# A change to a kernel

A Trainium2 kernel in raw Bass. Each change is traced through the code before it is run; then its result is given, and at the end why.

## The inputs

From the reference program:

~~~python
D_MODEL = 1024
BATCH = 1
SEQ = 1024
DEPTH = 2
N_A = max(1, DEPTH // 2)
N_B = DEPTH - N_A
D_CONV = D_MODEL
CONV_K = 3
N_HEADS = 16
HEAD_DIM = D_MODEL // N_HEADS
D_ATTN = N_HEADS * HEAD_DIM
Q_BLOCK = 128
EPS = 1e-6
DEPTH_2 = 1
HEAD_DIM_2 = 64
SWA_HEADS = 8
SWA_KV_HEADS = 2
SWA_GROUP = SWA_HEADS // SWA_KV_HEADS
WINDOW = 128
DIFF_HEADS = 4
DIFF_VDIM = 2 * HEAD_DIM_2
BLOCK = 128
D_FF = 2816
CONV_WIDTH = 3
RMS_EPS = 1e-6
NEG_INF = -1e30
SWA_Q = SWA_HEADS * HEAD_DIM_2
SWA_KV = SWA_KV_HEADS * HEAD_DIM_2
DIFF_QK = DIFF_HEADS * 2 * HEAD_DIM_2
DIFF_V = DIFF_HEADS * DIFF_VDIM
IN_COLS = SWA_Q + 2 * SWA_KV + 2 * DIFF_QK + DIFF_V + 2 * D_MODEL
_drawn_inputs = setup_inputs
def setup_inputs(seed=0):
    out = dict(first_inputs(seed))
    for name, value in second_inputs(seed + 1).items():
        if name != "x":
            out[name + "_2"] = value
    return out
def setup_inputs(seed=0):
    import zlib
    import numpy as np
    out = dict(_drawn_inputs(seed))
    spreads = {}
    factors = {'a_mod_b': 3.803,
     'a_norm_g': 3.612,
     'kv_mod_b': 8.0,
     'kv_norm_g': 8.0,
     'b_mod_b': 8.0,
     'b_norm_g': 8.0,
     'final_norm_g': 2.803,
     'norm1_g_2': 8.0,
     'swa_sinks_2': 200.0,
     'diff_subln_g_2': 45.981,
     'norm2_g_2': 8.0,
     'conv_b_2': 25.121,
     'final_g_2': 22.742}
    for name, (base, spread) in spreads.items():
        noise = np.random.default_rng([zlib.crc32(name.encode()), seed]).standard_normal(out[name].shape)
        drawn = base * np.exp(spread * noise) if base else spread * noise
        out[name] = __import__('jax').numpy.asarray(drawn.astype(out[name].dtype))
    for name, factor in factors.items():
        out[name] = (out[name] * factor).astype(out[name].dtype)
    return out
~~~

## The kernel

This version passes the check below. Parts that the changes do not touch are left out, as marked.

~~~python
from contextlib import ExitStack
import numpy as np
import concourse.bass as bass
from concourse import mybir
F32 = mybir.dt.float32
F32R = mybir.dt.float32r
ALU = mybir.AluOpType
ACT = mybir.ActivationFunctionType
AX_X = mybir.AxisListType.X
P = 128
T = 1024
D = 1024
KC = D // P
HALF = T // 2
# ... lines 15 to 64 left out
U_KV = U_AOUT + 2 * KC
U_QZ = U_KV + 2 * KC
# ... lines 67 to 96 left out
P1, P2, P6, P5, P7, P4, P3 = range(7)
# ... lines 98 to 128 left out
SWA_STEPS = 2 * SWA_HEADS
# ... lines 130 to 185 left out
        before = [used[b] for b in takes if used[b] is not None]
# ... lines 187 to 193 left out
def program(nc, a, out, known):
    names = {}
    ctx = ExitStack()
    with ctx:
# ... lines 198 to 200 left out
        KIB = 1024
        AT_X, AT_A, AT_B = base, base + 32 * KIB, base + 96 * KIB
        AT_W = base + 160 * KIB
        AT_M = AT_W + 24 * KIB
        AT_C = AT_M + 20 * KIB
        def at(name, offset, shape, dt=F32):
            return nc.alloc_sbuf_tensor_at(name, [P] + shape, dt, offset=offset)
        X = at("X", AT_X, [KC, T])
        opA = at("opA", AT_A, [2, KC, T], F32R)
# ... lines 210 to 218 left out
        small = at("small", AT_C + 2560, [100])
# ... lines 220 to 230 left out
        hn = at("hn", AT_M + 8 * KIB, [2, HALF])
# ... lines 232 to 309 left out
        def hn_of(n, x):
            if n in ("n1", "n2"):
                hf, j = divmod(x, KC)
                return opBf[:, 0, j, HALF:T] if hf else opBf[:, j // QK, j % QK, 0:HALF]
            return hn[:, x % 2, :]
# ... lines 315 to 379 left out
        pe_done, act_done, dve_done, pool_done = sem("pe_done"), sem("act_done"), sem("dve_done"), sem("pool_done")
# ... lines 381 to 406 left out
        def now(s):
            return total.get(id(s), 0)
        def step(s, *name, by=1):
# ... lines 410 to 415 stand in the diff
            return dve_done if u in SPLIT_BY_DVE else pool_done
        def reader(u):
# ... lines 418 to 421 left out
            on_act = (range(U_KV + KC, U_QZ), range(U_QZ + KC, U_BOUT), range(U_IN2 + 13, U_BRANCH))
# ... lines 423 to 434 left out
        LAMS, SUBG, NSINK, MX, RS, RI, QS = 37, 38, 39, 47, 63, 79, 95
# ... lines 436 to 448 left out
        def second_loads(sp):
# ... lines 450 to 455 left out
            def diff_keys(q):
                j, m = diff_map(q)
                slot = key_slot(q)
                if q == 1:
                    sp.wait_ge(pe_done, at("seven", U_IN2, LAST_IN2, P3))
# ... lines 461 to 468 left out
            def swa_keys_values(g):
                if g:
                    sp.wait_ge(pe_done, at("seven", U_IN2, LAST_IN2, P3))
# ... lines 472 to 506 left out
            sp.wait_ge(pe_done, at("seven", U_IN2, LAST_IN2, P7))
            sp.wait_ge(dve_done, at("seven_w", U_IN2, LAST_IN2, P3))
# ... lines 509 to 515 left out
            sp.wait_ge(pe_done, at("seven", U_IN2, LAST_IN2, P3))
# ... lines 517 to 577 left out
        def stick_pe(pe):
            def scores(n):
# ... lines 580 to 587 left out
                for k0 in range(0, (i + 1) * P, HALF):
# ... lines 589 to 591 left out
                    last = k0 + width == (i + 1) * P
# ... lines 593 to 790 left out
        def stick_act(act):
            for n in range(STICK_ITEMS + OUT_LAG + 1):
# ... lines 793 to 805 left out
                if 0 <= m < STICK_ITEMS:
                    for p in range(stick_item(m)[1] // NQ + 1):
# ... lines 808 to 814 left out
                        act.activation(dst, src, ACT.Copy).then_inc(act_done, 1)
                        step(act_done, "stick_hi", c)
        def second_act(act):
            act.preload_act_table_set("natural_log_exp_and_others")
            def exps(x):
                n, hf = divmod(x, 2)
                act.wait_ge(dve_done, at("sec_p", x, 0))
                for b in range(NQ):
                    c = x % 4 * 4 + b
                    p = prob[x % PROBS][:, b * 2 * P:(b + 1) * 2 * P]
                    act.activation(p, p, ACT.Exp, bias=small[:, MX + c:MX + c + 1], scale=-2.0 ** -(n + 1),
                                   accum_out=small[:, RS + c:RS + c + 1]).then_inc(act_done, 1)
                    step(act_done, "sec_e", x, 0)
                c = x % 4 * 4
                act.activation(small[:, RI + c:RI + c + 4], small[:, MX + c:MX + c + 4],
                               ACT.Exp, bias=small[:, SINK + n:SINK + n + 1]).then_inc(act_done, 1)
                step(act_done, "sec_e", x, 0)
            def rows_exp(x):
# ... lines 833 to 835 left out
                for m in (1, 0):
# ... lines 837 to 839 left out
                    act.activation(p, p, ACT.Exp, bias=small[:, MX + c:MX + c + 1], scale=-1.0,
                                   accum_out=small[:, RS + c:RS + c + 1]).then_inc(act_done, 1)
                    step(act_done, "sec_e", x, m)
            def copies(x):
                for p in range(second_pieces(x)):
# ... lines 845 to 849 left out
                    act.activation(copy_slot(x, p), PS[:, turn_bank(c), 0:piece_width(x, p)], ACT.Copy).then_inc(act_done, 1)
                    step(act_done, "sec_aT", x, p)
            def swa_high(x):
# ... lines 853 to 855 left out
                act.activation(opA[:, 0, j, hf * HALF:(hf + 1) * HALF], PS[:, 6 + hf, :], ACT.Copy).then_inc(act_done, 1)
                step(act_done, "swa_hi", j, hf)
            def square(h):
                x = items_of(h)[-1]
                act.wait_ge(pe_done, at("sec_pv", x, second_pieces(x) - 1))
                if h == LAST_HALF:
                    act.wait_ge(dve_done, at("sec_n", STEPS - PAIRS))
                elif h:
                    act.wait_ge(dve_done, at("sec_o", h - 1))
                act.activation(half_tile(h)[:, 0, :], PS[:, 6 + h % 2, :], ACT.Square).then_inc(act_done, 1)
                step(act_done, "sec_sq", h)
# ... lines 867 to 876 left out
            def diff_high(h):
                j, hf = divmod(h, 2)
                act.wait_ge(dve_done, at("sec_o", h))
                act.activation(opA[:, 0, 4 + j, hf * HALF:(hf + 1) * HALF], half_tile(h)[:, 1, :], ACT.Copy).then_inc(act_done, 1)
# ... lines 881 to 924 left out
        def second_dve(dve):
            def swa_probs(x):
                n, hf = divmod(x, 2)
                m = small[:, MX + x % 4 * 4:MX + x % 4 * 4 + 4]
# ... lines 929 to 932 left out
                else:
                    dve.wait_ge(pool_done, at("seven_sum", U_IN2, LAST_IN2, P3))
                    for row in range(2):
                        dve.wait_ge(act_done, at("in2_used", in2_unit(LAST_IN2, row)))
                for b in range(NQ):
                    k = slice(b * 2 * P, (b + 1) * 2 * P)
                    dve.tensor_tensor_reduce(out=prob[x % PROBS][:, k], in0=bias[:, hf, k],
                                             in1=banks(2 * (x % 2))[:, k], scale=1.0,
# ... lines 941 to 946 stand in the diff
            def diff_probs(x):
# ... lines 948 to 954 left out
                for m in (1, 0):
# ... lines 956 to 972 left out
                    dve.tensor_tensor_reduce(out=pair[(x - SWA_STEPS) % PAIRS][m][:, 0:w], in0=bias[:, 0, T - w:],
                                             in1=PS[:].rearrange("p b t -> p (b t)")[:, bank * HALF:bank * HALF + w],
                                             scale=1.0, scalar=-MASKED * 1e3, op0=ALU.add, op1=ALU.min,
                                             accum_out=small[:, c:c + 1]).then_inc(dve_done, 1)
# ... lines 977 to 993 stand in the diff
                    step(dve_done, "sec_n", x)
            def combine_reciprocal(x):
                c = x % 4 * 4
                dve.wait_ge(act_done, at("sec_e", x, 0))
                dve.reciprocal(small[:, RI + c + 1:RI + c + 2], small[:, RS + c + 1:RS + c + 2]).then_inc(dve_done, 1)
                step(dve_done, "sec_r", x)
            def combine(x):
                c, w = x % 4 * 4, (diff_item(x)[1] + 1) * P
                r, f = small[:, RI + c + 1:RI + c + 2], small[:, RI + c:RI + c + 1]
                p0, p1 = (pair[(x - SWA_STEPS) % PAIRS][m][:, 0:w] for m in range(2))
                dve.wait_ge(dve_done, at("sec_r", x))
                dve.scalar_tensor_tensor(out=f, in0=r, scalar=small[:, LAMS:LAMS + 1], in1=small[:, RS + c:RS + c + 1],
# ... lines 1006 to 1008 left out
                dve.scalar_tensor_tensor(out=p0, in0=p1, scalar=f, in1=p0, op0=ALU.mult, op1=ALU.add).then_inc(dve_done, 1)
                step(dve_done, "sec_n", x)
            def swa_low(x):
# ... lines 1012 to 1014 left out
                dve.tensor_tensor(opA[:, 1, j, t], PS[:, 6 + hf, :], opA[:, 0, j, t].bitcast(F32),
# ... lines 1016 to 1044 left out
        def _(sp):
# ... lines 1046 to 1073 left out
            sp.dma_start(small[:, SINK:SINK + 8], a["swa_sinks_2"].to_broadcast([P, 8])).then_inc(vec_in[1], 16)
# ... lines 1075 to 1077 left out
            def mod_loads(pieces):
                for n in pieces:
# ... lines 1080 to 1088 left out
                    if n == EARLY_PIECES:
                        sp.wait_ge(pe_done, at("v_T", U_QZ - 1))
# ... lines 1091 to 1118 left out
            def reload_half_spilled(q, j):
                for hf in range(2):
                    sp.wait_ge(x_half[hf], at("x_half", q, hf))
                if q == U_FFN:
                    sp.wait_ge(pe_done, at("seven", q, SEVENS[q] - 1, P3))
# ... lines 1124 to 1255 left out
        def _(pool):
# ... lines 1257 to 1277 left out
            def split(u):
                s = u % 2
                chunks = UNITS[u][3]
                raw, hi, lo = w_raw[:, s, 0:chunks], w_hi[:, s, 0:chunks], w_lo[:, s, 0:chunks]
                if u in OPENING:
                    raw, hi, lo = blocks(u)
# ... lines 1284 to 1289 left out
                if u in APART:
                    raw, hi, lo = blocks(u)
# ... lines 1292 to 1303 left out
                pool.tensor_copy(hi, raw).then_inc(pool_done, 1)
                step(pool_done)
                pool.wait_ge(pool_done, now(pool_done))
                pool.tensor_tensor(lo, raw, hi.bitcast(F32), ALU.subtract).then_inc(pool_done, 1)
                step(pool_done, "split", u)
            def stick_consts():
                pool.wait_ge(x_out, at("x_out", 0))
                pool.wait_ge(pe_done, at("v_T", U_QZ - 1))
# ... lines 1312 to 1334 left out
            def stick_pool():
                def finish(j, hf):
# ... lines 1337 to 1340 left out
                    pool.tensor_copy(opA[:, 0, j, t], s_o[:, hf, :]).then_inc(pool_done, 1)
# ... lines 1342 to 1358 left out
            def second_pool():
                far = -MASKED * 512
                for hf in range(2):
                    w = bias[:, hf, :].rearrange("p (b k) -> p b k", b=NQ)
                    pool.wait_ge(pe_done, at("seven", U_IN2, LAST_IN2 - 1, P7))
# ... lines 1364 to 1379 left out
                for g in range(2):
                    if g:
                        pool.wait_ge(pe_done, at("seven", U_IN2, LAST_IN2, P3))
                    else:
                        pool.wait_ge(pe_done, at("seven", U_IN2, LAST_IN2, P5))
                        pool.wait_ge(dve_done, at("seven_w", U_IN2, LAST_IN2, P3))
# ... lines 1386 to 1400 left out
                def own_scale(x):
# ... lines 1402 to 1404 left out
                    pool.wait_ge(act_done, at("sec_e", x, 0))
# ... lines 1406 to 1408 left out
                def square_eps(h):
# ... lines 1410 to 1412 left out
                    pool.tensor_tensor(squares_of, squares_of,
                                       diff_diag[:, NQ * (h % 2):NQ * (h % 2) + NQ, :], ALU.add).then_inc(pool_done, 1)
                    step(pool_done, "sec_sq_eps", h)
                def low(h):
# ... lines 1417 to 1420 left out
                    pool.tensor_tensor(opA[:, 1, 4 + j, t], half_tile(h)[:, 1, :], opA[:, 0, 4 + j, t].bitcast(F32),
# ... lines 1422 to 1443 left out
            def weight_sums(q, i):
                a11, a12, a21, a22 = (seven_raw(i, r, k) for r in range(2) for k in range(2))
                for which, in0, in1, op in ((P5, a21, a22, ALU.add), (P6, seven_sum(P5), a11, ALU.subtract),
                                            (P7, a11, a21, ALU.subtract), (P3, a12, seven_sum(P6), ALU.subtract)):
                    pool.wait_ge(seven_in[i % 2], at("seven_in", q, i))
                    if i:
                        pool.wait_ge(dve_done, at("seven_w", q, i - 1, which))
# ... lines 1451 to 1457 stand in the diff
                if u == U_BOUT:
# ... lines 1459 to 1470 left out
        def _(pe):
# ... lines 1472 to 1483 left out
            def unit(u, op_in, ready=None, turned=None, norms=()):
# ... lines 1485 to 1490 left out
                if u == APART[2]:
                    pe.wait_ge(act_done, at("v_hi", U_QZ - 1))
# ... lines 1493 to 1598 left out
            def down(hf, g, n):
# ... lines 1600 to 1604 left out
                if hf == 1 and g == 0:
                    pe.wait_ge(dve_done, at("x_new", "fin2", n - 2, 1) if n >= 2 else at("x_new", "fin2", n * 2 + 5, 0))
# ... lines 1607 to 1626 left out
            def column_sums(hf):
                pe.wait_ge(dve_done, at("sq_add", "fin2", KC - 1, hf))
# ... lines 1629 to 1633 left out
            def turn_row(tb):
                pe.wait_ge(dve_done, at("x_new", "fin2", KC - 1, tb // NQ))
# ... lines 1636 to 1721 left out
            for n in range(KC):
# ... lines 1723 to 1728 left out
                for hf in range(2):
                    rhs = lambda part, k: opA[:, part, k, hf * HALF:(hf + 1) * HALF]
# ... lines 1731 to 1735 left out
            quad(U_FFN, opA, "n2", ("n2",))
# ... lines 1737 to 1754 left out
        def _(act):
            def act_norm(n, hf):
# ... lines 1757 to 1763 stand in the diff
                    act.wait_ge(act_done, now(act_done))
                    act.activation(M[3][:, t], M[3][:, t], ACT.Exp, scale=-0.5).then_inc(act_done, 1)
# ... lines 1766 to 1772 stand in the diff
                    act.wait_ge(act_done, now(act_done))
                    act.activation(M[1][:, t], M[1][:, t], ACT.Exp, scale=-0.5).then_inc(act_done, 1)
                    step(act_done, "rstd", n, hf)
            def act_v(u, x):
# ... lines 1777 to 1780 left out
                if u < U_IN2:
# ... lines 1782 to 1788 stand in the diff
            def act_v_hi(u, x):
# ... lines 1790 to 1796 stand in the diff
                act.wait_ge(act_done, at("v_hi", u))
                act.dma_start(dst, vplain[:, u % 2, 0, :]).then_inc(v_stored[u % 2], 16)
                step(v_stored[u % 2], "v_stored", u, by=16)
            def act_hn(n, x, shift):
# ... lines 1801 to 1819 stand in the diff
                if u in ASIDE:
                    act.wait_ge(pe_done, at("unit", QUADS[u - ASIDE[u]] + KC - 1, 0))
                elif u - 2 in ASIDE:
# ... lines 1823 to 1829 stand in the diff
                act.preload_act_table_set("natural_log_exp_and_others")
                for i in range(2 * KC):
# ... lines 1832 to 1834 left out
                    square(norms[0], j, hf)
                    if i == KC:
# ... lines 1837 to 1850 stand in the diff
                        x = hf * KC + j
                        if x == 4 and n != "b":
                            act_norm(n, 1)
                        if x == 3 and n == "b":
                            act_v(U_QZ - 1, KC - 1)
                        if x == 11 and n == "b":
# ... lines 1857 to 1863 stand in the diff
                if n != "a":
                    act.wait_ge(dve_done, at("x_new", n, j, hf))
                if j >= 2 and n == "a":
                    act.wait_ge(pe_done, at("square_sum", KC * hf + j - 2))
                elif j >= 2:
# ... lines 1869 to 1882 stand in the diff
            act.wait_ge(act_done, now(act_done))
            act.activation(small[:, SILU_C:SILU_C + 16], cols[:, 0:16], ACT.Silu).then_inc(act_done, 1)
            step(act_done, "silu_c")
            for n in range(2 * KC):
                hf, j = divmod(n, KC)
                act.wait_ge(pe_done, at("x_T", n))
# ... lines 1889 to 1895 stand in the diff
            act.wait_ge(dve_done, at("lam_sum"))
            act.wait_ge(act_done, now(act_done))
            act.activation(small[:, LAM + 2:LAM + 4], small[:, LAM:LAM + 2], ACT.Exp).then_inc(act_done, 1)
            step(act_done, "lam_exp")
            for j in range(KC):
                u = U_AIN + 4 * j
                for hf in range(2):
# ... lines 1903 to 1905 left out
                    act.wait_ge(act_done, at("hi", "a", 15))
                    act.wait_ge(dve_done, at("lo", "a", 15))
                    act.wait_ge(act_done, now(act_done))
                    act.activation(cs[:, hf, :], PS[:, bank(u, hf), :], ACT.Copy).then_inc(act_done, 1)
# ... lines 1910 to 1918 left out
                for hf in range(2):
                    act.wait_ge(dve_done, at("yz", j, hf))
                    act.wait_ge(act_done, now(act_done))
                    act.activation(opB[:, 0, j, hf * HALF:(hf + 1) * HALF], yt[:, hf, :], ACT.Copy).then_inc(act_done, 1)
                    step(act_done, "yh", j, hf)
            act_half_stage("kv", U_KV, KV_SHIFT, ("kv",))
            def weight_high(q, i, which):
# ... lines 1926 to 1935 left out
                else:
                    act.wait_ge(x_half[which == P3], at("x_half", q, int(which == P3)))
                    act.wait_ge(dve_done, at("xn", NORM_OF[q], 2 * KC - 1))
                if (q, i, which) == (U_IN2, LAST_IN2, P7):
                    act.wait_ge(dve_done, at("seven_w", q, i, P5))
                    act.wait_ge(pool_done, at("seven_sum", q, i, P3))
                act.activation(seven_weight(q, i, which, 0), seven_source(i, which), ACT.Copy).then_inc(act_done, 1)
                step(act_done, "seven_hi", q, i, which)
            def token_high(q, which, c):
# ... lines 1945 to 1947 left out
                act.activation(token_part(which, 0, c), token_sum(which, c), ACT.Copy).then_inc(act_done, 1)
                step(act_done, "token_hi", q, which, c)
            def snap(q, i, n):
                act.wait_ge(pe_done, at("seven", q, i, (P1, P6, P7)[n]))
# ... lines 1952 to 1965 left out
                act.activation(block_tile(q, i, 1)[:, 0:HALF] if n == 2 else M[1][:, n * HALF:(n + 1) * HALF],
                               PS[:, seven_bank(i, P1), :], ACT.Copy).then_inc(act_done, 1)
                step(act_done, "snap", q, i, n)
            def in2_copy(i, row):
                u = in2_unit(i, row)
                act.wait_ge(pe_done, at("unit", u, 1))
                act.wait_ge(dve_done, at("lo", "n1", 2 * KC - 1))
                act.activation(block_tile(U_IN2, i, row)[:], banks(bank(u, 0)), ACT.Copy).then_inc(act_done, 1)
                step(act_done, "in2_copy", u)
            def in2_use(i, row):
# ... lines 1976 to 1986 left out
                if kind == "value":
                    act.wait_ge(pe_done, at("v_T", u))
                    first = seven_bank(i, P1) + 2 * row
                    act.activation(in2_plain(row), PS[:, first:first + 2, :], ACT.Copy).then_inc(act_done, 1)
# ... lines 1991 to 1994 left out
                else:
                    act.activation(in2_stage(row, 0), halves_of(tile[:]), ACT.Copy, scale=in2_scale(in2_place(u))).then_inc(act_done, 1)
# ... lines 1997 to 2014 left out
            def in2_act():
# ... lines 2016 to 2051 left out
                weight_high(q, 1, P7)
# ... lines 2053 to 2055 left out
                for i in range(1, SEVENS[q]):
# ... lines 2057 to 2059 left out
                    weight_high(q, i, P3)
# ... lines 2061 to 2074 left out
                    weight_high(q, i + 1, P7)
# ... lines 2076 to 2078 left out
                    in2_store(SEVENS[q] - 1, row)
            def act_hl(u, former, scale):
# ... lines 2081 to 2087 stand in the diff
                act.wait_ge(dve_done, at("hl_lo", u))
                act.wait_ge(act_done, at("hl_hi", u))
# ... lines 2090 to 2106 left out
            act_stores([U_QZ + n for n in range(KC)], [(q_dram, n * P) for n in range(KC)], [QSCALE] * KC,
                       (U_KV + KC - 2, U_KV + KC - 1))
            for n in range(KC):
                u = U_QZ + KC + n
# ... lines 2111 to 2122 left out
            for n in range(KC):
                for hf in range(2):
                    act.wait_ge(dve_done, at("mz", n, hf))
                    act.wait_ge(act_done, now(act_done))
                    act.activation(opB[:, 0, n, hf * HALF:(hf + 1) * HALF], d_o[:, hf, :], ACT.Copy).then_inc(act_done, 1)
                    step(act_done, "mh", n, hf)
            act_half_stage("n2", U_FFN, SHIFT2, ("n2",))
            def first_copies(f, u):
                for hf in range(2):
                    act.wait_ge(pe_done, at("unit", u, 1))
                    act.wait_ge(dve_done, at("fconv", f - 1, 1) if f else at("lo", "n2", 15))
                    act.activation(M[0][:, hf * HALF:(hf + 1) * HALF], PS[:, bank(u, hf), :], ACT.Copy).then_inc(act_done, 1)
# ... lines 2135 to 2140 left out
            def z_high(f, hf):
# ... lines 2142 to 2146 left out
                act.activation(z_part(f, 0, hf), yt[:, hf, :], ACT.Copy).then_inc(act_done, 1)
# ... lines 2148 to 2236 left out
            def column_rstd(hf):
                r = small[:, RS + NQ * hf:RS + NQ * hf + NQ]
                act.wait_ge(pe_done, at("norm_sum", "fin2", hf))
                act.wait_ge(act_done, now(act_done))
                act.activation(r, PS[:, 2 * hf, 0:NQ], ACT.Ln, bias=small[:, EPS_COL:EPS_COL + 1],
# ... lines 2242 to 2245 left out
                step(act_done, "rstd", "fin2", hf)
            act.preload_act_table_set("natural_log_exp_and_others")
            for n in range(KC):
                square("fin2", n, 0)
            square("fin2", 0, 1)
            column_rstd(0)
            for n in range(1, KC):
                square("fin2", n, 1)
            column_rstd(1)
        @block.vector
        def _(dve):
            def mod_steps(pieces):
                for n in pieces:
# ... lines 2259 to 2262 left out
                    c = small[:, src:src + 1]
                    dve.wait_ge(mod_in[n % 2], at("mod_in", n))
# ... lines 2265 to 2275 stand in the diff
            def mod_unit(u):
                if u - 1 in MOD_SUM_IN:
# ... lines 2278 to 2280 left out
            def mod_out(g):
# ... lines 2282 to 2286 left out
                dve.tensor_tensor(mod[:, g, :], sums, cols[:, b:b + KC], ALU.add).then_inc(dve_done, 1)
                step(dve_done, "mod_out", g)
            def gains(gname, scale):
                g = cols[:, C[gname]:C[gname] + KC]
                dve.wait_ge(dve_done, now(dve_done))
                dve.scalar_tensor_tensor(out=small[:, GS:GS + KC], in0=mod[:, scale, :], scalar=1.0, in1=g,
                                         op0=ALU.add, op1=ALU.mult).then_inc(dve_done, 1)
                step(dve_done, "gains", gname)
            def sq_add(n, j, hf):
                t = slice(hf * HALF, (hf + 1) * HALF)
                slot = M[4][:, t] if n == "n1" else (M[0] if j % 2 == 0 else M[2])[:, t] if n == "a" else sq_slot(n, j)
# ... lines 2298 to 2316 stand in the diff
                dve.tensor_tensor(M[3][:, t], M[3][:, t], PS[:, 6 + hf, :], ALU.mult).then_inc(dve_done, 1)
                step(dve_done, "mean_n1", hf)
# ... lines 2319 to 2325 stand in the diff
                r = M[3] if n == "n1" else M[1]
                hf, j = divmod(x, KC)
                t = slice(hf * HALF, (hf + 1) * HALF)
                if not (n == "n1" or j):
                    dve.wait_ge(act_done, at("rstd", "kv" if n == "b" else n, hf))
                if n == "a" and x == 0:
# ... lines 2332 to 2345 stand in the diff
                names[("h_" + n, j, hf)] = names[("lo", n, x)]
            def parts(n, gname, scale, u_last, ready=0):
                gains(gname, scale)
                for x in range(2 * KC + 1):
                    if ready <= x < 2 * KC:
                        xn_part(n, x, None if u_last is None else (u_last, u_last))
                    if x:
                        lo_part(n, x - 1)
# ... lines 2354 to 2360 stand in the diff
                u0 = QUADS[q]
                def adds(j, hf):
                    for m in norms:
                        sq_add(m, j, hf)
                for i in range(2 * KC):
# ... lines 2366 to 2373 left out
                    if i == KC:
                        gains(gname, scale)
                        if n == "n1":
                            c = C["final_norm_g"]
                            dve.wait_ge(dve_done, now(dve_done))
                            dve.tensor_tensor(small[:, GS:GS + KC], small[:, GS:GS + KC], cols[:, c:c + KC], ALU.mult).then_inc(dve_done, 1)
                            step(dve_done)
# ... lines 2381 to 2392 stand in the diff
                lo_part(n, KC - 1)
                if n == "n1":
                    mean_n1(1)
                    rstd_n1(1)
                for x in range(KC, 2 * KC + 1):
                    if x < 2 * KC:
                        xn_part(n, x, dead)
                    if x > KC:
                        lo_part(n, x - 1)
# ... lines 2402 to 2408 left out
            def first_steps(g, ks):
                for kc in ks:
                    src = SILU_C + 8 * MODS[g][2] + kc
                    c = small[:, src:src + 1]
# ... lines 2413 to 2419 left out
                    else:
                        dve.wait_ge(dve_done, now(dve_done))
                        dve.scalar_tensor_tensor(out=acc[:], in0=first_mods[g][:, kc, :], scalar=c,
                                                 in1=acc[:], op0=ALU.mult, op1=ALU.add).then_inc(dve_done, 1)
# ... lines 2424 to 2433 left out
            dve.reduce_sum(small[:, LAM:LAM + 2], lam_rows[:, 512:640].rearrange("p (i d) -> p i d", i=2), AX_X).then_inc(dve_done, 1)
# ... lines 2435 to 2455 left out
            dve.tensor_scalar(small[:, NSINK:NSINK + 8], small[:, SINK:SINK + 8], -1.0, None, ALU.mult).then_inc(dve_done, 1)
# ... lines 2457 to 2462 left out
            def conv(src, w, j, kc, hf, bias_col, name):
# ... lines 2464 to 2471 left out
                else:
                    dve.wait_ge(dve_done, now(dve_done))
                    dve.tensor_scalar(o, src[:, t0:t0 + HALF], w_of(2), b, ALU.mult, ALU.add).then_inc(dve_done, 1)
                    step(dve_done)
                for tap, back in ((1, 1), (0, 2)):
                    lo = max(0, back - t0)
                    dve.wait_ge(dve_done, now(dve_done))
                    dve.scalar_tensor_tensor(out=o[:, lo:], in0=src[:, t0 + lo - back:t0 + HALF - back],
                                             scalar=w_of(tap), in1=o[:, lo:], op0=ALU.mult, op1=ALU.add).then_inc(dve_done, 1)
# ... lines 2481 to 2520 left out
            def residual(n, u, gate, j, hf, back=None):
                t = slice(hf * HALF, (hf + 1) * HALF)
                at_bank = down_bank(hf, j) if n == "fin2" else bank(u, hf)
# ... lines 2524 to 2530 stand in the diff
                step(dve_done, "x_new", n, j, hf)
                names[("free", u)] = names[("x_new", n, j, hf)]
# ... lines 2533 to 2539 stand in the diff
                step(dve_done, "hl_lo", u)
# ... lines 2541 to 2548 left out
            for n in range(KC):
                mod_unit(U_QZ + n)
                hl_lo(U_QZ + n, QSCALE)
            for n in range(KC, 2 * KC + 1):
                mod_unit(U_QZ + n)
            stick_dve(dve)
            half_stage("n1", U_IN2, B_GATE, 0, ("fin1", "n1"), "norm1_g_2", SCALE1, (U_BOUT + KC - 1, U_BOUT + 2 * KC - 1))
# ... lines 2556 to 2567 left out
            def token_sums(q, c0):
                for which, last in ((P5, None), (P7, P5), (P6, P7), (P4, P6)):
                    for c in (c0, c0 + 1):
# ... lines 2571 to 2576 left out
                        else:
                            dve.wait_ge(dve_done, at("token_sum", q, last, c))
                        dve.tensor_tensor(out_of, in0, in1, ALU.subtract).then_inc(dve_done, 1)
                        step(dve_done, "token_sum", q, which, c)
            def block_sum(q, i, row, hf):
# ... lines 2582 to 2600 left out
                dve.tensor_tensor(tile[:, hf * HALF:(hf + 1) * HALF], former, PS[:, seven_bank(i, which), :],
                                  ALU.add).then_inc(dve_done, 1)
# ... lines 2603 to 2611 left out
            def in2_dve():
# ... lines 2613 to 2622 left out
                for which in (P6, P5, P7, P4):
# ... lines 2624 to 2633 left out
                for i in range(SEVENS[q]):
                    if i:
                        weight_low(q, i + 1, P1)
                        weight_low(q, i, P3)
# ... lines 2638 to 2644 left out
                    weight_low(q, i + 1, P7)
# ... lines 2646 to 2648 left out
            def scale_x(n, gname, j, hf):
                t = slice(hf * HALF, (hf + 1) * HALF)
# ... lines 2651 to 2657 stand in the diff
            dve.wait_ge(pool_done, at("q_scales"))
            in2_dve()
            second_dve(dve)
            dve.wait_ge(gates_in, at("gates_in"))
            for n in range(KC):
# ... lines 2663 to 2666 left out
                for hf in range(2):
                    t = slice(hf * HALF, (hf + 1) * HALF)
# ... lines 2669 to 2691 stand in the diff
                    names[("h_merged", n, hf)] = names[("merged", n, hf)]
                if n < KC - 1:
# ... lines 2694 to 2709 left out
            def tap(f, hf, back):
# ... lines 2711 to 2717 left out
                dve.scalar_tensor_tensor(out=yt[:, hf, lo:], in0=M[0][:, t0 + lo - back:t0 + HALF - back],
                                         scalar=cols[:, w:w + 1], in1=yt[:, hf, lo:], op0=ALU.mult,
                                         op1=ALU.add).then_inc(dve_done, 1)
# ... lines 2721 to 2792 left out
            def row_out(tb):
                c = RS + tb
                row = M[ROW_PLACES[tb % 4]]
                dve.wait_ge(act_done, at("rstd", "fin2", tb // NQ))
# ... lines 2797 to 2832 left out
~~~

## The check

Each version is built for the chip and then run in the instruction-level simulator with its race detector on. The run must end, and the outputs must be finite and agree with the reference within bounds. A version can fail by a data race, a semaphore race, a deadlock, NaN or inf, wrong values, a read of memory that it has not written, or a refusal by the build. The simulator fills memory that was never written with NaN and refuses most reads of bytes that still belong to an earlier tile. The race detector takes semaphore waits and drains, with what follows from them, as order. Queue order serves between TensorE's matmuls and transposes, except in the row-tile case below; on another engine it does not order a compute instruction's write after an earlier compute instruction's read, whatever the distance. It also counts as data races, when nothing orders them, two engines on one PSUM bank and 32-partition quadrant, reads included; two matmuls from different row tiles of one tiling mode into one bank and quadrant; and two Pool instructions in which different Q7 cores both read or both write the same 16 partitions, the cores being counted from each operand's start partition. A wait on an engine's compute instruction covers its earlier compute instructions. Most reads of SBUF or PSUM bytes last written under another tensor's name are refused, padding included.

## Change 1, to the kernel above

~~~diff
--- before.py
+++ after.py
@@ -410,6 +410,8 @@
             total[id(s)] = now(s) + by
             if name:
                 names[name] = now(s)
+        def older(s, n):
+            return now(s) - n
         def at(*name):
             return known.get(name, 0)
         def split_by(u):
@@ -941,6 +943,10 @@
                                              scalar=-MASKED * 1e3, op0=ALU.add, op1=ALU.min,
                                              accum_out=m[:, b:b + 1]).then_inc(dve_done, 1)
                     step(dve_done)
+                    if x and b == 1:
+                        swa_total(x - 1)
+                    if x and b == 2:
+                        swa_reciprocal(x - 1)
                 dve.wait_ge(dve_done, now(dve_done))
                 dve.tensor_scalar(m, m, 2.0 ** -(n + 1), small[:, NSINK + n:NSINK + n + 1], ALU.mult, ALU.min).then_inc(dve_done, 1)
                 step(dve_done, "sec_p", x, 0)
@@ -977,17 +983,26 @@
                     step(dve_done, "sec_p", x, m)
                     if m and x - 1 >= SWA_STEPS:
                         combine_reciprocal(x - 1)
+            def swa_total(x):
+                c = x % 4 * 4
+                r = small[:, RI + c:RI + c + 4]
+                dve.wait_ge(act_done, at("sec_e", x, 0))
+                dve.wait_ge(dve_done, older(dve_done, 1))
+                dve.tensor_tensor(r, r, small[:, RS + c:RS + c + 4], ALU.add).then_inc(dve_done, 1)
+                step(dve_done, "swa_total", x)
+            def swa_reciprocal(x):
+                c = x % 4 * 4
+                r = small[:, RI + c:RI + c + 4]
+                dve.wait_ge(dve_done, at("swa_total", x))
+                dve.reciprocal(r, r).then_inc(dve_done, 1)
+                step(dve_done, "swa_r", x)
             def swa_norm(x):
                 c = x % 4 * 4
                 r = small[:, RI + c:RI + c + 4]
-                dve.wait_ge(act_done, at("sec_e", x, 0))
-                dve.wait_ge(dve_done, now(dve_done))
-                dve.tensor_tensor(r, r, small[:, RS + c:RS + c + 4], ALU.add).then_inc(dve_done, 1)
-                step(dve_done)
-                dve.wait_ge(dve_done, now(dve_done))
-                dve.reciprocal(r, r).then_inc(dve_done, 1)
-                step(dve_done)
-                dve.wait_ge(dve_done, now(dve_done))
+                if x == SWA_STEPS - 1:
+                    swa_total(x)
+                    swa_reciprocal(x)
+                dve.wait_ge(dve_done, at("swa_r", x))
                 for b in range(NQ):
                     p = prob[x % PROBS][:, b * 2 * P:(b + 1) * 2 * P]
                     dve.tensor_scalar(p, p, r[:, b:b + 1], None, ALU.mult).then_inc(dve_done, 1)
@@ -1451,7 +1466,7 @@
                     else:
                         pool.wait_ge(x_half[1], at("x_half", q, 1))
                         pool.wait_ge(dve_done, at("xn", NORM_OF[q], 2 * KC - 1))
-                    pool.wait_ge(pool_done, now(pool_done))
+                    pool.wait_ge(pool_done, older(pool_done, 1) if which in (P7, P3) else now(pool_done))
                     pool.tensor_tensor(seven_sum(which), in0, in1, op).then_inc(pool_done, 1)
                     step(pool_done, "seven_sum", q, i, which)
             for u in range(len(UNITS)):
@@ -1757,7 +1772,7 @@
                 t = slice(hf * HALF, (hf + 1) * HALF)
                 if n == "n1":
                     act.wait_ge(dve_done, at("mean_n1", hf))
-                    act.wait_ge(act_done, now(act_done))
+                    act.wait_ge(act_done, older(act_done, 1))
                     act.activation(M[3][:, t], M[3][:, t], ACT.Ln, bias=small[:, EPS_COL:EPS_COL + 1],
                                    scale=1.0 / D).then_inc(act_done, 1)
                     step(act_done)
@@ -1766,7 +1781,7 @@
                     step(act_done, "rstd2", hf)
                 else:
                     act.wait_ge(pe_done, at("norm_sum", n, hf))
-                    act.wait_ge(act_done, now(act_done))
+                    act.wait_ge(act_done, older(act_done, 1))
                     act.activation(M[1][:, t], PS[:, 4 + hf, :], ACT.Ln, bias=small[:, EPS_COL:EPS_COL + 1],
                                    scale=1.0 / D).then_inc(act_done, 1)
                     step(act_done)
@@ -1782,7 +1797,7 @@
                     act.wait_ge(dve_done, at("mod_step", EARLY_PIECES - 1))
                 else:
                     act.wait_ge(dve_done, at("sq_add", "n1", KC - 1, 1))
-                act.wait_ge(act_done, now(act_done))
+                act.wait_ge(act_done, older(act_done, 1))
                 act.activation(vt[:], banks(bank(u, 0)), ACT.Copy).then_inc(act_done, 1)
                 step(act_done, "vt", u)
                 names[("free", u)] = names[("vt", u)]
@@ -1790,7 +1805,7 @@
                 act.wait_ge(pe_done, at("v_T", u))
                 if x >= 2:
                     act.wait_ge(v_stored[(u - 2) % 2], at("v_stored", u - 2))
-                act.wait_ge(act_done, now(act_done))
+                act.wait_ge(act_done, older(act_done, 1))
                 act.activation(vplain[:, u % 2, 0, :], banks(4), ACT.Copy).then_inc(act_done, 1)
                 step(act_done, "v_hi", u)
             def store_v(u, x, dst):
@@ -1801,19 +1816,22 @@
                 hf, j = divmod(x, KC)
                 s = x % 2
                 act.wait_ge(dve_done, at("gains", "a_norm_g") if n == "a" and x < 2 else at("xn", n, x))
-                act.wait_ge(act_done, now(act_done))
+                act.wait_ge(act_done, older(act_done, 1))
                 act.activation(hn_of(n, x), xn[:, s, :], ACT.Identity, bias=mod[:, shift, j:j + 1],
                                scale=small[:, GS + j:GS + j + 1]).then_inc(act_done, 1)
                 step(act_done, "hn", n, x)
-            def act_part(n, x, shift):
+            def act_hi(n, x):
                 hf, j = divmod(x, KC)
+                if n == "b" and j == 0:
+                    act.wait_ge(pe_done, at("unit", U_QZ - 1, hf))
+                act.wait_ge(act_done, at("hn", n, x))
+                act.activation(opA[:, 0, j, hf * HALF:(hf + 1) * HALF], hn_of(n, x), ACT.Copy).then_inc(act_done, 1)
+                step(act_done, "hi", n, x)
+            def act_part(n, x, shift, last):
                 if (n, x) != ("b", 0):
                     act_hn(n, x, shift)
-                if n == "b" and j == 0:
-                    act.wait_ge(pe_done, at("unit", U_QZ - 1, hf))
-                act.wait_ge(act_done, now(act_done))
-                act.activation(opA[:, 0, j, hf * HALF:(hf + 1) * HALF], hn_of(n, x), ACT.Copy).then_inc(act_done, 1)
-                step(act_done, "hi", n, x)
+                if x and x - 1 >= last:
+                    act_hi(n, x - 1)
             def act_split(u):
                 raw, hi, _ = blocks(u)
                 act.wait_ge(w_in[u % 2], at("w_in", u))
@@ -1823,7 +1841,6 @@
                     act.wait_ge(pe_done, at("unit", u - 4, 1))
                 else:
                     act.wait_ge(pe_done, at("unit", u - 2, 1))
-                act.wait_ge(act_done, now(act_done))
                 act.activation(hi, raw, ACT.Copy).then_inc(act_done, 1)
                 step(act_done, "w_hi", u)
             def act_half_stage(n, q, shift, norms):
@@ -1837,14 +1854,16 @@
                         for m in norms:
                             act_norm(m, 0)
                     if KC < i < 2 * KC - 1:
-                        act_part(n, j - 1, shift)
+                        act_part(n, j - 1, shift, 0)
                 act_split(q + 3)
-                act_part(n, KC - 2, shift)
-                act_part(n, KC - 1, shift)
+                act_part(n, KC - 2, shift, 0)
+                act_part(n, KC - 1, shift, 0)
+                act_hi(n, KC - 1)
                 for m in norms:
                     act_norm(m, 1)
                 for x in range(KC, 2 * KC):
-                    act_part(n, x, shift)
+                    act_part(n, x, shift, KC)
+                act_hi(n, 2 * KC - 1)
             def act_parts(n, shift):
                 for hf in range(2):
                     for j in range(KC):
@@ -1857,7 +1876,8 @@
                             act_v_hi(U_QZ - 1, KC - 1)
                         if x == 12 and n == "b":
                             store_v(U_QZ - 1, KC - 1, v_dram[KC - 1])
-                        act_part(n, x, shift)
+                        act_part(n, x, shift, 0)
+                act_hi(n, 2 * KC - 1)
             def square(n, j, hf):
                 t = slice(hf * HALF, (hf + 1) * HALF)
                 slot = (M[0] if j % 2 == 0 else M[2])[:, t] if n == "a" else sq_slot(n, j)
@@ -1869,14 +1889,14 @@
                     act.wait_ge(dve_done, at("sq_add", n, j - 2, hf))
                 elif hf and n != "a":
                     act.wait_ge(dve_done, at("sq_add", n, KC - 2 + j, 0))
-                act.wait_ge(act_done, now(act_done))
+                act.wait_ge(act_done, older(act_done, 1))
                 act.activation(slot, X[:, j, t], ACT.Square).then_inc(act_done, 1)
                 step(act_done, "sq", n, j, hf)
                 if n == "fin1":
                     c = C["final_norm_g"] + j
                     if j:
                         act.wait_ge(dve_done, at("sq_add", "n1", j - 1, hf))
-                    act.wait_ge(act_done, now(act_done))
+                    act.wait_ge(act_done, older(act_done, 1))
                     act.activation(M[4][:, t], X[:, j, t], ACT.Square, scale=cols[:, c:c + 1]).then_inc(act_done, 1)
                     step(act_done, "sq", "n1", j, hf)
             act.wait_ge(dve_done, at("cols"))
@@ -1889,7 +1909,9 @@
                 act.wait_ge(act_done, now(act_done))
                 act.activation(X[:, j, hf * HALF:(hf + 1) * HALF], PS[:, n % 4, :], ACT.Copy).then_inc(act_done, 1)
                 step(act_done, "x_set", n)
-                square("a", j, hf)
+                if n:
+                    square("a", (n - 1) % KC, (n - 1) // KC)
+            square("a", KC - 1, 1)
             act.preload_act_table_set("natural_log_exp_and_others")
             act_norm("a", 0)
             act_parts("a", A_SHIFT)
@@ -2081,7 +2103,6 @@
                 act.wait_ge(pe_done, at("unit", u, 1))
                 if former is not None:
                     act.wait_ge(stored[former % 2], at("stored", former))
-                act.wait_ge(act_done, now(act_done))
                 act.activation(stage[:, u % 2, 0, :], banks(bank(u, 0)), ACT.Copy, scale=scale).then_inc(act_done, 1)
                 step(act_done, "hl_hi", u)
             def store_hl(u, dram, row0):
@@ -2265,11 +2286,11 @@
                     if n % MOD_PIECES == 0:
                         dve.wait_ge(pe_done, at("mod_sum", g - 1))
                     if kc == 0:
-                        dve.wait_ge(dve_done, now(dve_done))
+                        dve.wait_ge(dve_done, older(dve_done, 1))
                         dve.tensor_scalar(acc, mod_raw[:, n % 2, :], c, None, ALU.mult).then_inc(dve_done, 1)
                         step(dve_done, "mod_step", n)
                     else:
-                        dve.wait_ge(dve_done, now(dve_done))
+                        dve.wait_ge(dve_done, older(dve_done, 1))
                         dve.scalar_tensor_tensor(out=acc, in0=mod_raw[:, n % 2, :], scalar=c, in1=acc,
                                                  op0=ALU.mult, op1=ALU.add).then_inc(dve_done, 1)
                         step(dve_done, "mod_step", n)
@@ -2298,19 +2319,19 @@
                 total = M[3] if n == "n1" else M[1]
                 if j == 0:
                     dve.wait_ge(act_done, at("sq", n, j, hf))
-                    dve.wait_ge(dve_done, now(dve_done))
+                    dve.wait_ge(dve_done, now(dve_done) if n == "fin2" else older(dve_done, 1))
                     dve.tensor_copy(total[:, t], slot).then_inc(dve_done, 1)
                     step(dve_done, "sq_add", n, j, hf)
                 else:
                     dve.wait_ge(act_done, at("sq", n, j, hf))
-                    dve.wait_ge(dve_done, now(dve_done))
+                    dve.wait_ge(dve_done, now(dve_done) if n == "fin2" else older(dve_done, 1))
                     dve.tensor_tensor(total[:, t], total[:, t], slot, ALU.add).then_inc(dve_done, 1)
                     step(dve_done, "sq_add", n, j, hf)
             def mean_n1(hf):
                 t = slice(hf * HALF, (hf + 1) * HALF)
                 dve.wait_ge(act_done, at("rstd", "fin1", hf))
                 dve.wait_ge(pe_done, at("norm_sum", "n1", hf))
-                dve.wait_ge(dve_done, now(dve_done))
+                dve.wait_ge(dve_done, older(dve_done, 1))
                 dve.tensor_tensor(M[3][:, t], M[1][:, t], M[1][:, t], ALU.mult).then_inc(dve_done, 1)
                 step(dve_done)
                 dve.wait_ge(dve_done, now(dve_done))
@@ -2319,7 +2340,7 @@
             def rstd_n1(hf):
                 t = slice(hf * HALF, (hf + 1) * HALF)
                 dve.wait_ge(act_done, at("rstd2", hf))
-                dve.wait_ge(dve_done, now(dve_done))
+                dve.wait_ge(dve_done, older(dve_done, 1))
                 dve.tensor_tensor(M[3][:, t], M[3][:, t], M[1][:, t], ALU.mult).then_inc(dve_done, 1)
                 step(dve_done)
             def xn_part(n, x, dead):
@@ -2332,14 +2353,13 @@
                     dve.wait_ge(pe_done, at("norm_sum", "a", 1))
                 if dead is not None and j == 0:
                     dve.wait_ge(pe_done, at("unit", dead[hf], hf))
-                dve.wait_ge(dve_done, now(dve_done))
+                dve.wait_ge(dve_done, now(dve_done) if n == "n1" and j == 0 else older(dve_done, 1))
                 dve.tensor_tensor(xn[:, x % 2, :], X[:, j, t], r[:, t], ALU.mult).then_inc(dve_done, 1)
                 step(dve_done, "xn", n, x)
             def lo_part(n, x):
                 hf, j = divmod(x, KC)
                 t = slice(hf * HALF, (hf + 1) * HALF)
                 dve.wait_ge(act_done, at("hi", n, x))
-                dve.wait_ge(dve_done, now(dve_done))
                 dve.tensor_tensor(opA[:, 1, j, t], hn_of(n, x), opA[:, 0, j, t].bitcast(F32),
                                   ALU.subtract).then_inc(dve_done, 1)
                 step(dve_done, "lo", n, x)
@@ -2354,7 +2374,6 @@
             def dve_split(u):
                 raw, hi, lo = blocks(u)
                 dve.wait_ge(act_done, at("w_hi", u))
-                dve.wait_ge(dve_done, now(dve_done))
                 dve.tensor_tensor(lo, raw, hi.bitcast(F32), ALU.subtract).then_inc(dve_done, 1)
                 step(dve_done, "split", u)
             def half_stage(n, q, gate, back, norms, gname, scale, dead):
@@ -2381,12 +2400,13 @@
                             mean_n1(0)
                     if n == "n1" and i == KC + 1:
                         rstd_n1(0)
-                    if KC + 1 < i < 2 * KC:
-                        lo_part(n, j - 2)
                     if KC < i < 2 * KC - 1:
                         xn_part(n, j - 1, dead)
+                    if KC + 1 < i < 2 * KC - 1:
+                        lo_part(n, j - 2)
                 adds(KC - 1, 1)
                 xn_part(n, KC - 2, dead)
+                lo_part(n, KC - 3)
                 xn_part(n, KC - 1, dead)
                 dve_split(q + 3)
                 lo_part(n, KC - 2)
@@ -2524,7 +2544,7 @@
                 dve.wait_ge(pe_done, at("unit", u, hf))
                 if back is not None:
                     dve.wait_ge(x_back[j], at("x_back", back, j))
-                dve.wait_ge(dve_done, now(dve_done))
+                dve.wait_ge(dve_done, older(dve_done, 1))
                 dve.scalar_tensor_tensor(out=X[:, j, t], in0=PS[:, at_bank, :],
                                          scalar=mod[:, gate, j:j + 1], in1=X[:, j, t], op0=ALU.mult,
                                          op1=ALU.add).then_inc(dve_done, 1)
@@ -2533,7 +2553,6 @@
             half_stage("kv", U_KV, A_GATE, None, ("kv",), "kv_norm_g", KV_SCALE, (U_AOUT - 1, U_AOUT - 1))
             def hl_lo(u, scale):
                 dve.wait_ge(act_done, at("hl_hi", u))
-                dve.wait_ge(dve_done, now(dve_done))
                 dve.scalar_tensor_tensor(out=stage[:, u % 2, 1, :], in0=banks(bank(u, 0)),
                                          scalar=scale, in1=stage[:, u % 2, 0, :].bitcast(F32), op0=ALU.mult,
                                          op1=ALU.subtract).then_inc(dve_done, 1)
@@ -2651,7 +2670,7 @@
                 c = C[gname] + j
                 dve.wait_ge(rstd_in, at("rstd_in"))
                 dve.wait_ge(x_back[j], at("x_back", 1, j))
-                dve.wait_ge(dve_done, now(dve_done))
+                dve.wait_ge(dve_done, older(dve_done, 1))
                 dve.scalar_tensor_tensor(out=X[:, j, t], in0=X[:, j, t], scalar=cols[:, c:c + 1],
                                          in1=M[1][:, t], op0=ALU.mult, op1=ALU.mult).then_inc(dve_done, 1)
                 step(dve_done, "x_" + n, j, hf)
@@ -2669,23 +2688,23 @@
                     dve.wait_ge(pe_done, at("unit", u, 1))
                     if n:
                         dve.wait_ge(act_done, at("mh", n - 1, hf))
-                    dve.wait_ge(dve_done, now(dve_done))
+                    dve.wait_ge(dve_done, older(dve_done, 1))
                     dve.tensor_tensor(d_o[:, hf, :], gates[:, n, t], PS[:, 2 * s + hf, :], ALU.mult).then_inc(dve_done, 1)
                     step(dve_done)
                     dve.wait_ge(pe_done, at("sec_pv", STEPS - 1, second_pieces(STEPS - 1) - 1))
-                    dve.wait_ge(dve_done, now(dve_done))
+                    dve.wait_ge(dve_done, older(dve_done, 1))
                     dve.tensor_tensor(M[4 - 1][:, t], gates[:, KC + n, t], PS[:, 4 + 2 * s + hf, :], ALU.mult).then_inc(dve_done, 1)
                     step(dve_done)
                 names[("free", u)] = now(dve_done)
                 for hf in range(2):
                     t = slice(hf * HALF, (hf + 1) * HALF)
-                    dve.wait_ge(dve_done, now(dve_done))
+                    dve.wait_ge(dve_done, older(dve_done, 1))
                     dve.tensor_tensor(d_o[:, hf, :], d_o[:, hf, :], M[3][:, t], ALU.add).then_inc(dve_done, 1)
                     step(dve_done, "mz", n, hf)
                 for hf in range(2):
                     t = slice(hf * HALF, (hf + 1) * HALF)
                     dve.wait_ge(act_done, at("mh", n, hf))
-                    dve.wait_ge(dve_done, now(dve_done))
+                    dve.wait_ge(dve_done, older(dve_done, 1))
                     dve.tensor_tensor(opB[:, 1, n, t], d_o[:, hf, :], opB[:, 0, n, t].bitcast(F32),
                                       ALU.subtract).then_inc(dve_done, 1)
                     step(dve_done, "merged", n, hf)
~~~

### Trace

1. Hunks in order.
- `older(s, n)` returns `now(s) - n`.
- `swa_probs` gains `swa_total(x-1)` at b=1 and `swa_reciprocal(x-1)` at b=2 (`small` columns RI and RS); `swa_norm` keeps only the scaling, plus both calls at x=15.
- Pool `weight_sums`: P7 and P3 wait `older`.
- ACT `act_norm`, `act_v`, `act_v_hi`, `act_hn`, `square`: `older`. `act_split` and `hl_hi` lose their own-engine wait.
- `act_part` now issues hn(x), then hi(x-1). The trailing `act_hi` calls are new. Stage "a" squares lag by one.
- DVE `mod_steps`, `sq_add` (except fin2), `mean_n1`, `rstd_n1`, `xn_part`, `residual`, `scale_x` and the merge loop: `older`. `lo_part`, `dve_split`, `hl_lo`: own wait removed.
- `half_stage`: xn before lo, the lo range shortened by one trip, and lo(KC-3) moved after the loop.

2. `swa_total(x-1)`. Do its inputs land first? RI and RS come from ACT. `step(act_done, "sec_e", x, 0)` is repeated, so the name holds its last value, which is the RI exponential. The wait covers both. The reciprocal waits on `swa_total`, and the scaling waits on `swa_r`. At x=15 both are called in `swa_norm`. Slot c = x%4*4 is rewritten by ACT four items later, behind a wait on a `sec_p` that covers all earlier DVE work. Exps(x-1) waits only for `sec_p`(x-1), which precedes probs(x). The complete ACT call order is left out, but no printed line makes a cycle.

3. Pool sums. P6 reads sum(P5) and waits fully. P7 = a11-a21 may run beside P6. P3 reads sum(P6), and `older` leaves only P7 open, so P6 is complete. Whether `seven_sum(P7)` shares bytes with `seven_sum(P5)` is left out.

4. hn slots on ACT. The order is hn(1), hi(0), hn(2), hi(1). hn(2) overwrites the slot that hi(0), its direct predecessor, reads, and `older(act_done, 1)` does not cover hi(0). However, hn(2) waits for `xn`(2). On DVE, xn(2) comes after lo(0), and lo(0) waits for `hi`(0). This closes through DVE.
- The DVE order in `half_stage` is xn0; xn1, lo0; xn2, lo1; up to xn5, lo4; then xn6, lo5, xn7, split, lo6, lo7; xn8; xn9, lo8; and so on. Each xn(x) has lo(x-2) before it, so the rule holds at x=2, 7 and 15.
- xn slots: xn(x) overwrites what hn(x-2) read. lo(x-2) passed its wait on hi(x-2), which itself waits for hn(x-2). Ordered.

5. Deadlock in that order? lo(5) waits for hi(5), which follows hn(6), which waits for xn(6); xn(6) is issued before lo(5). lo(7) waits for hi(7), issued explicitly after part 7. lo(8) waits for hi(8), after hn(9), after xn(9). lo(15) has the final `act_hi`. No cycle.

6. Stage "a". x_set(n) is followed by square(n-1). `older` covers x_set(n-1) because x_set(n) itself waited for everything before it. The last square(15) follows square(14), so x_set(15) is covered. The PE order of transposes and square sums is left out.

7. Norm chains. `mean_n1` writes M[3], then multiplies with a full wait. Ln waits for `mean_n1`, and Exp has a full wait. `rstd_n1` waits for `rstd2`. xn(n1, 0) and xn(n1, 8) read M[3] directly after `rstd_n1`, and the conditional keeps `now` there. Ordered.

8. Merge loop. Instructions are d0, m0, d1, m1, a0, a1, l0, l1. a0 needs d0 and m0, with only m1 open. a1 needs d1 and m1, with only a0 open. l0 needs a0, with a1 open. l1 needs a1, with l0 open. The next d0 needs l0, and at least l1 stands between. Each distance is at least two.

9. `sq_add` accumulates `total[:, t] = total[:, t] + slot`, so a step depends on the step before it. With `older(dve_done, 1)`, at least one other DVE instruction must stand between two steps. For norms ("fin1", "n1") the two totals M[1] and M[3] alternate, which suffices. For ("kv",) and ("n2",) there is one total, M[1]. Inside the loop a `residual` separates two trips.

10. The end of the loop is the case to run by hand. `adds(KC - 1, 1)` after the loop means that trip i adds square i-1, so trip 15 adds (6, 1). Before the change, trip 15 also ran `lo_part(n, 5)` after it, because the condition was `KC + 1 < i < 2 * KC`. Now that condition ends at `2 * KC - 1`, and xn has the same bound, so nothing printed follows the adds in trip 15. The next DVE instruction printed is `sq_add(kv, 7, 1)`. If trip 15 runs residual(7, 1) and then adds(6, 1), and nothing left out follows them, the two `sq_add` are adjacent. Both touch M[1][:, 512:1024], and the second reads what the first writes.

11. Does another wait order them? `sq_add`(7,1) waits for ACT `sq`(7,1). That square waits for `x_new`(7,1) and `sq_add`(5,1). The ACT instruction before it in trip 14 is hn(5)/hi(4), tied to xn(5), which is earlier than adds(6,1). None covers `sq_add`(6,1). The Trainium skill's Vector engine page says the DRAIN does not make a same-engine read-after-write safe. The body lines placing residual and adds within the trip are left out. With adds ahead of residual the residual would separate them, but residual first is the usual pipelining, since ACT squares it next. This suspicion stays open, leaning to a failure.

12. Other places. `scale_x` writes X[:, j, t] and `residual` reads it; adjacency for one j would race, but the call sites are left out. `mod_steps` accumulates `acc`. The separate tests `n % MOD_PIECES == 0` and `kc == 0` suggest several pieces per kc, hence alternating parts, but the slice is left out. For `hl_hi` and `hl_lo`, reuse of `stage` is behind `stored[former]`. `act_v_hi` is behind `v_stored`. The `w_hi` buffers are behind the PE unit waits.

13. Weighing: the slot rotation, merge loop and softmax changes close on printed lines. The loss of lo(5) between the last two `sq_add` of a single-norm stage may leave a read and write of M[1] with no covering wait, subject to the lines left out. It would appear first in stage kv. The forecast is a data race on M[1].

Verdict before the run: it fails with a data race (chance of passing: 35 in 100).

### Result

The version passed the check.

## Why change 1 passed

A near version failed with a data race:

~~~text
RaceCondition: Single-core race (core 0)
READ(X_49) without proper synchronization with prior op WRITE(X_49) which is Activation instruction #2, but this READ is only synchronized with Activation instructions through #1.
Prior Instruction I-17573 : ACT Activation wait:S[act_done]>=1 out=[dt.float32@X_49_set:[[8192, 128], [1, 512]]] in=[dt.float32@PS_set:[[4096, 128], [1, 512]], 0, 1, 0] func=ActivationFunctionType.Copy  update:S[act_done]++1
Current Instruction I-17575 : ACT Activation wait:S[act_done]>=1 out=[dt.float32@M0_55_set:[[1024, 128], [1, 512]]] in=[dt.float32@X_49_set:[[8192, 128], [1, 512]], 0, 1, 0] func=ActivationFunctionType.Square  update:S[act_done]++1
~~~

From that version to this one:

~~~diff
--- before.py
+++ after.py
@@ -1910,5 +1910,7 @@
                 act.activation(X[:, j, hf * HALF:(hf + 1) * HALF], PS[:, n % 4, :], ACT.Copy).then_inc(act_done, 1)
                 step(act_done, "x_set", n)
-                square("a", j, hf)
+                if n:
+                    square("a", (n - 1) % KC, (n - 1) // KC)
+            square("a", KC - 1, 1)
             act.preload_act_table_set("natural_log_exp_and_others")
             act_norm("a", 0)
@@ -2318,10 +2320,10 @@
                 if j == 0:
                     dve.wait_ge(act_done, at("sq", n, j, hf))
-                    dve.wait_ge(dve_done, older(dve_done, 1))
+                    dve.wait_ge(dve_done, now(dve_done) if n == "fin2" else older(dve_done, 1))
                     dve.tensor_copy(total[:, t], slot).then_inc(dve_done, 1)
                     step(dve_done, "sq_add", n, j, hf)
                 else:
                     dve.wait_ge(act_done, at("sq", n, j, hf))
-                    dve.wait_ge(dve_done, older(dve_done, 1))
+                    dve.wait_ge(dve_done, now(dve_done) if n == "fin2" else older(dve_done, 1))
                     dve.tensor_tensor(total[:, t], total[:, t], slot, ALU.add).then_inc(dve_done, 1)
                     step(dve_done, "sq_add", n, j, hf)
@@ -2399,10 +2401,11 @@
                     if n == "n1" and i == KC + 1:
                         rstd_n1(0)
-                    if KC + 1 < i < 2 * KC:
-                        lo_part(n, j - 2)
                     if KC < i < 2 * KC - 1:
                         xn_part(n, j - 1, dead)
+                    if KC + 1 < i < 2 * KC - 1:
+                        lo_part(n, j - 2)
                 adds(KC - 1, 1)
                 xn_part(n, KC - 2, dead)
+                lo_part(n, KC - 3)
                 xn_part(n, KC - 1, dead)
                 dve_split(q + 3)
~~~

The easiest place to break is the stage "a" loop. `x_set` writes `X[:, j, ...]`, and `square` reads it after a wait of only `older(act_done, 1)`, which leaves the instruction just before it uncovered. `if n: square("a", (n - 1) % KC, (n - 1) // KC)` puts at least one ACT instruction between writer and reader: square(n-1) follows x_set(n), so its wait covers x_set(n-1). The last `square("a", KC - 1, 1)` follows square(14), so x_set(15) is covered.

The near version called `square("a", j, hf)` directly after x_set. `silu_c` is increment 1 and x_set(0) is 2, so the square waited for 2 - 1 = 1. The message shows this: I-17575 waits `S[act_done]>=1` and reads X, which I-17573, "Activation instruction #2", wrote. The deciding rule comes from the message and the check: issue order on ACT does not complete a write.

The order in `half_stage` matters too. With `act_part` issuing hn(x) before hi(x-1), lo(0) ahead of xn(1) would wait for hi(0), behind hn(1), which waits for xn(1). Placing `xn_part(n, j - 1, dead)` first breaks that cycle. Not run: the near version's race was reported instead.

On a chip. No chip run of this version is shown, and a pass in the simulator leaves that open.

The trace in hindsight. Step 11 leaned the wrong way, and step 13 ranked its result first. It supposed residual before adds in a trip of `half_stage` because "residual first is the usual pipelining". No printed line gives that order. What is printed is `adds(KC - 1, 1)` after the loop, and `square` with `if n != "a": act.wait_ge(dve_done, at("x_new", n, j, hf))`. If adds(6, 1) comes before residual(7, 1), the residual stands between the two sums, and the last sum is also ordered through `sq`(7, 1) and `x_new`(7, 1). Step 11 named the first half of this and still leaned to failure. The run reports no race on M[1], so the passing version does not have this second fault in the checker's view; that another DVE instruction, a `dve_split`, stands between the two sums is likely. Steps 4, 5 and 6 hold when recounted. Step 6 closed the X risk correctly but was not named in the weighing as the riskiest access.

To carry over. When a full own-engine wait becomes "all but the last instruction", list each instruction's immediate predecessor, first and last trips included, and check that it shares no bytes in conflict or is ordered by another wait. Where a producer's order is shifted too, check that the partner engine issues its side in an order that closes no cycle.
